# A change to a kernel

A Trainium2 kernel in raw Bass. Each change is traced through the code before it is run; then its result is given, and at the end why.

## The inputs

From the reference program:

~~~python
D_MODEL = 1024
BATCH = 1
SEQ = 512
DEPTH = 2
RET_HEADS = 4
RET_QK_DIM = D_MODEL // RET_HEADS
RET_V_DIM = 2 * RET_QK_DIM
RET_QK_W = RET_HEADS * RET_QK_DIM
RET_V_W = RET_HEADS * RET_V_DIM
RET_CHUNK = 128
ROPE_BASE = 10000.0
SB_HEADS = 16
SB_DIM = 64
SB_W = SB_HEADS * SB_DIM
SB_BLOCK = 128
D_FF = 4 * D_MODEL
N_MOD = 6
EPS = 1e-6
GN_EPS = 1e-5
IN_SPLITS = (RET_QK_W, RET_QK_W, RET_V_W, RET_V_W, SB_W, SB_W, SB_W, D_MODEL, D_MODEL)
IN_W = sum(IN_SPLITS)
kernel_name = "hybrid_retention_stickbreaking_gated_block"
_drawn_inputs = setup_inputs
def setup_inputs(seed: int = 0) -> dict:
    key = jax.random.key(seed)
    ks = jax.random.split(key, 16)
    f32 = jnp.float32
    def w(k, shape, fan_in):
        return jax.random.normal(k, shape, f32) * (fan_in ** -0.5)
    def gain(k, shape):
        return 1.0 + 0.02 * jax.random.normal(k, shape, f32)
    return {
        "x": jax.random.normal(ks[0], (BATCH, SEQ, D_MODEL), f32),
        "c": jax.random.normal(ks[1], (BATCH, D_MODEL), f32),
        "norm_mix_g": gain(ks[2], (DEPTH, D_MODEL)),
        "w_in": w(ks[3], (DEPTH, D_MODEL, IN_W), D_MODEL),
        "w_ret_out": w(ks[4], (DEPTH, RET_V_W, D_MODEL), RET_V_W),
        "w_sb_out": w(ks[5], (DEPTH, SB_W, D_MODEL), SB_W),
        "w_mix_out": w(ks[6], (DEPTH, D_MODEL, D_MODEL), D_MODEL),
        "norm_mlp_g": gain(ks[7], (DEPTH, D_MODEL)),
        "w_up": w(ks[8], (DEPTH, D_MODEL, D_FF), D_MODEL),
        "w_down": w(ks[9], (DEPTH, D_FF, D_MODEL), D_FF),
        "w_ada": w(ks[10], (DEPTH, D_MODEL, N_MOD * D_MODEL), D_MODEL),
        "b_ada": 0.02 * jax.random.normal(ks[11], (DEPTH, N_MOD * D_MODEL), f32),
        "final_g": gain(ks[12], (D_MODEL,)),
    }
def setup_inputs(seed=0):
    import zlib
    import numpy as np
    out = dict(_drawn_inputs(seed))
    spreads = {}
    factors = {'norm_mix_g': 3.283, 'norm_mlp_g': 2.876, 'final_g': 2.878}
    for name, (base, spread) in spreads.items():
        noise = np.random.default_rng([zlib.crc32(name.encode()), seed]).standard_normal(out[name].shape)
        drawn = base * np.exp(spread * noise) if base else spread * noise
        out[name] = __import__('jax').numpy.asarray(drawn.astype(out[name].dtype))
    for name, factor in factors.items():
        out[name] = (out[name] * factor).astype(out[name].dtype)
    return out
~~~

## The kernel

This version passes the check below. Parts that the changes do not touch are left out, as marked.

~~~python
import math
from contextlib import ExitStack
import numpy as np
import concourse.bass as bass
# ... lines 5 to 10 stand in the diff
TB = SEQ // P
UNIT = 256
IN_W = 11264
RET_HEADS, RET_QK, RET_V = 4, 256, 512
SB_HEADS, SB_DIM = 16, 64
SB_GROUPS = SB_HEADS * SB_DIM // UNIT
D_FF = 4096
QUARTERS = D_FF // D
MODS = 6
SHIFT1, SCALE1, GATE1, SHIFT2, SCALE2, GATE2 = range(MODS)
# ... lines 21 to 29 left out
SB_OUT = GB_LAST + 1
MIX = SB_OUT + 4
MLP = MIX + 4
# ... lines 33 to 39 left out
ADA_BATCH = 4
# ... lines 41 to 43 left out
def has_ada(layer, i, batch):
    return layer < DEPTH - 1 or i < RET_LOOPS - 1 or batch == 0
ADA_STEPS = ADA_UNITS + ADA_CREDIT
LO_CREDIT = 4
OFF = [0, 512, 1024, 896]
# ... lines 49 to 55 stand in the diff
        self.eng, self.sem, self.base, self.count = eng, sem, 0, 0
    def mark(self, ins):
        ins.then_inc(self.sem, 1)
        self.count += 1
    def settle(self):
        self.eng.wait_ge(self.sem, self.base + self.count)
    def link(self, ins):
        self.mark(ins)
        self.settle()
def hybrid_trunk(nc, x, c, norm_mix_g, w_in, w_ret_out, w_sb_out, w_mix_out, norm_mlp_g,
# ... lines 66 to 68 left out
    ds = bass.ds
    EXP_LN = "natural_log_exp_and_others"
    ctx = ExitStack()
    with ctx:
        def sb(name, shape, dt=f32):
            return ctx.enter_context(nc.sbuf_tensor(name, shape, dt))
        def sem(name):
            return ctx.enter_context(nc.semaphore(name))
        x_T = sb("x_T", [P, KT, SEQ])
        h_hi = sb("h_hi", [P, KT, SEQ], f32r)
        h_lo = sb("h_lo", [P, KT, SEQ], f32r)
        y_hi = sb("y_hi", [P, KT, SEQ], f32r)
        y_lo = sb("y_lo", [P, KT, SEQ], f32r)
        ya = sb("ya", [P, KT, SEQ])
        w_raw = sb("w_raw", [P, 2, KT, UNIT])
        w_hi = sb("w_hi", [P, 4, KT, P], f32r)
        w_lo = sb("w_lo", [P, 4, KT, P], f32r)
# ... lines 86 to 91 left out
        work = sb("work", [P, WORK])
        v_hi = nc.alloc_sbuf_tensor_at("v_hi", [P, TB, RET_V], f32r, offset=work_base + 4 * V_AT)
        p_lo = nc.alloc_sbuf_tensor_at("p_lo", [P, CAUSAL], f32r, offset=work_base + 4 * P_AT)
        ident = sb("ident", [P, P])
        ones = sb("ones", [P, P])
# ... lines 97 to 99 left out
        mod = sb("mod", [P, (DEPTH * MODS + 2) * KT])
        vecs = sb("vecs", [P, 6, KT])
        c_act = sb("c_act", [P, KT])
        one_c = sb("one_c", [P, 1])
        n_scale = sb("n_scale", [P, 2 * DEPTH * KT])
        n_shift = sb("n_shift", [P, 2 * DEPTH * KT])
        eps_c = sb("eps_c", [P, 1])
        gn_eps_c = sb("gn_eps_c", [P, 1])
        def part(at, *shape):
            n = math.prod(shape)
            assert at + n <= WORK
            v = work[:, at:at + n]
            if len(shape) == 2:
                v = v.rearrange("p (a b) -> p a b", a=shape[0])
            if len(shape) == 3:
                v = v.rearrange("p (a b c) -> p a b c", a=shape[0], b=shape[1])
            return v
# ... lines 117 to 121 left out
        x_tok = ya[:, :, :].rearrange("p a b -> p (a b)").rearrange("p (t d) -> p t d", t=TB)
# ... lines 123 to 127 left out
        rope_t = part(8192, 2, SEQ)
# ... lines 129 to 135 left out
        sb_next = part(0, 3, 1024)
        sb_now = part(3072, 3, 1024)
        terms = part(6144, 2, CAUSAL)
        gate_t = part(8704, SEQ)
        sg = part(0, KT, SEQ)
# ... lines 141 to 147 stand in the diff
        def blocks(buf, i):
            return buf[:, i, :].rearrange("p (s d) -> p s d", s=TB)
# ... lines 150 to 157 stand in the diff
        ADA_BANK = RET_BANKS[2]
        def first_sum(d):
            return ada_sum[:, d % 4, :]
        def scores_of(a):
            return att_flat[:, 3 * a * SEQ:3 * a * SEQ + CAUSAL]
        rows_in, consts_in = sem("rows_in"), sem("consts_in")
        x_in, out_stored = sem("x_in"), sem("out_stored")
        first_in = [sem(f"first_in{s}") for s in range(3)]
        ada_in = [sem("ada_in0"), sem("ada_in1")]
        ada_summed, ada_turned, ada_taken = sem("ada_summed"), sem("ada_turned"), sem("ada_taken")
        first_summed, first_turned = sem("first_summed"), sem("first_turned")
        decay_in, rope_in = sem("decay_in"), sem("rope_in")
        raw_in = [sem("raw_in0"), sem("raw_in1")]
        consts_made, vecs_turned, vecs_ready = sem("consts_made"), sem("vecs_turned"), sem("vecs_ready")
        x_turned, x_ready, x_ready_dve = sem("x_turned"), sem("x_ready"), sem("x_ready_dve")
        c_sig, c_ready, ada_done, mods_ready = sem("c_sig"), sem("c_ready"), sem("ada_done"), sem("mods_ready")
        hi_ready, lo_ready = sem("hi_ready"), sem("lo_ready")
        proj_done = sem("proj_done")
# ... lines 176 to 181 stand in the diff
        moments_ready, ret_rstd_ready, ret_normed = (
            sem("moments_ready"), sem("ret_rstd_ready"), sem("ret_normed"))
        ret_turned, ret_gated, sig_ready = sem("ret_turned"), sem("ret_gated"), sem("sig_ready")
        z_done, log_ready, sp_ready = sem("z_done"), sem("log_ready"), sem("sp_ready")
        broken, weights_exp, weights_ready = sem("broken"), sem("weights_exp"), sem("weights_ready")
        sb_done, sb_half, sb_ready = sem("sb_done"), sem("sb_half"), sem("sb_ready")
        qk_now, v_now = sem("qk_now"), sem("v_now")
        gate_used, merged_sum, merged_half, merged_ready = (
            sem("gate_used"), sem("merged_sum"), sem("merged_half"), sem("merged_ready"))
        u_ready, u_half, u_split = sem("u_ready"), sem("u_half"), sem("u_split")
        y_turned, y_stored, y_stored_dve = (
            sem("y_turned"), sem("y_stored"), sem("y_stored_dve"))
        dve_own, act_own = sem("dve_own"), sem("act_own")
# ... lines 195 to 200 left out
        def _(sp):
            bias_rows = b_ada.rearrange("l (n p) -> (l n) p", p=P)
            sp.dma_start(rows[0:bias_rows.shape[0], :], bias_rows).then_inc(rows_in, 16)
            sp.dma_start(x_tok, x.rearrange("b (t p) d -> p (b t) d", p=P)).then_inc(x_in, 16)
            for n in range(ADA_FIRST):
                if n - 3 in FIRST_ON_PE:
                    sp.wait_ge(ada_done, FIRST_ON_PE.index(n - 3) + 1)
                elif n >= 3:
                    sp.wait_ge(first_summed, FIRST_ON_DVE.index(n - 3) + 1)
# ... lines 210 to 222 left out
            for layer in range(DEPTH):
# ... lines 224 to 251 left out
                def load_quarter(pair, f):
                    for m in range(4):
                        load(pair, MLP + m, wup_v[:, l1, :, ds(f * D + m * UNIT, UNIT)])
                    for m in range(4):
                        load(pair, MLP + 4 + m, wdown_v[:, l1, ds(KT * f, KT), m * UNIT:(m + 1) * UNIT])
                for f in range(QUARTERS - 1):
# ... lines 258 to 265 stand in the diff
        def _(pool):
            pool.memset(ident[:, :], 0.0).then_inc(consts_made, 1)
            pool.memset(ones[:, :], 1.0 / D).then_inc(consts_made, 1)
# ... lines 269 to 282 left out
            pool.sem_inc(lo_ready, LO_CREDIT)
            with pool.Fori(0, UNITS // 2) as v:
                for s in range(4):
                    pool.wait_ge(hi_ready, 4 * v + s + 1)
                    for part_of in range(4):
                        ks = slice(2 * part_of, 2 * part_of + 2)
                        ins = pool.tensor_tensor(w_lo[:, s, ks, :], w_raw[:, s // 2, ks, P * (s % 2):P * (s % 2 + 1)],
                                                 w_hi[:, s, ks, :], ALU.subtract)
                    ins.then_inc(lo_ready, 1)
        @block.scalar
        def _(act):
            own = Chain(act, act_own)
# ... lines 295 to 297 left out
            act.dma_start(decay_t[40:48, 0:P], final_g.rearrange("(n p) -> n p", p=P)).then_inc(consts_in, 16)
            act.wait_ge(vecs_ready, 1)
            act.activation(c_act[:, :], vecs[:, 0, :], ACT.Sigmoid).then_inc(c_sig, 1)
# ... lines 301 to 308 stand in the diff
                    act.activation(x_T[:, k, :], att[:, k % 6, :], ACT.Copy).then_inc(x_ready, 1)
                    act.wait_ge(x_ready, k // 2 + 1)
# ... lines 311 to 351 stand in the diff
                        head = 4 * layer + 2 * i + j
                        u = 6 * j
                        for unit in (u, u + 1):
                            for half in range(2):
                                products(pair, unit, half)
# ... lines 357 to 360 left out
                        for unit in (u + 2, u + 3):
                            for half in range(2):
                                products(pair, unit, half)
                                col = UNIT * (unit - u - 2)
                                act.activation(v_hi[:, 2 * half:2 * half + 2, col:col + UNIT],
                                               proj[:, half, :].rearrange("p (a n) -> p a n", a=2),
                                               ACT.Copy).then_inc(v_half, 1)
                            for half in range(2):
                                split_weights(pair, unit + 2, half)
                        for n, j in enumerate((0, 1, 3, 2)):
                            act.wait_ge(probs_made, 4 * head + n + 1)
                            act.activation(p_hi[:, OFF[j]:OFF[j] + WID[j]], p_ret[:, OFF[j]:OFF[j] + WID[j]],
                                           ACT.Copy).then_inc(probs_half, 1)
# ... lines 374 to 406 left out
                def gate(pair, unit, half, dst, done):
# ... lines 408 to 464 left out
                for half in range(2):
                    gate(first, GB_LAST, half, sg[:, 6 + half, :], bank_free[half])
                for m in range(4):
                    for half in range(2):
# ... lines 469 to 484 stand in the diff
                            k = 2 * m + half
                            products(pair, MLP + m, half)
                            act.activation(relu_t[:, half, :], proj[:, half, :], ACT.Relu).then_inc(bank_free[half], 1)
                            act.wait_ge(u_ready, KT * (4 * layer + f) + k + 1)
# ... lines 489 to 511 stand in the diff
            pe.wait_ge(consts_made, 10)
            pe.wait_ge(rows_in, 16)
            pe.wait_ge(consts_in, 64)
            pe.transpose(att[:, 0, 0:n_rows], rows[0:n_rows, :], ident[0:n_rows, 0:n_rows])
            pe.transpose(att[:, 0, n_rows:n_rows + 6 * KT], decay_t[0:6 * KT, 0:P],
                         ident[0:6 * KT, 0:6 * KT]).then_inc(vecs_turned, 1)
# ... lines 518 to 550 left out
            def half_unit(pair, unit, j, hi, lo, tile_ready=None):
                slot = 2 * (unit % 2) + j
                pe.wait_ge(lo_ready, 4 * pair + 2 * unit + j + 1 + LO_CREDIT)
                pe.wait_ge(bank_free[j], 2 * pair + unit + 1)
                for k in range(KT):
                    if tile_ready:
                        tile_ready(k)
                    for n, (w, a) in enumerate(((w_hi, hi), (w_hi, lo), (w_lo, hi))):
                        last = pe.matmul(proj[:, j, :], w[:, slot, k, :], a[:, k, :],
                                         start=k == 0 and n == 0, stop=k == KT - 1 and n == 2)
                last.then_inc(proj_done, 1)
            def whole_unit(pair, unit, hi, lo, tile_ready=None):
                for j in range(2):
                    half_unit(pair, unit, j, hi, lo, tile_ready if j == 0 else None)
            def first_unit(pair, unit, hi, lo, tile_ready, steps):
                k0 = 0
                for step in steps:
                    for j in range(2):
                        slot = 2 * (unit % 2) + j
                        if k0 == 0:
                            pe.wait_ge(lo_ready, 4 * pair + 2 * unit + j + 1 + LO_CREDIT)
                            pe.wait_ge(bank_free[j], 2 * pair + unit + 1)
                        for k in range(k0, k0 + step):
                            if j == 0:
                                tile_ready(k)
                            for n, (w, a) in enumerate(((w_hi, hi), (w_hi, lo), (w_lo, hi))):
                                last = pe.matmul(proj[:, j, :], w[:, slot, k, :], a[:, k, :],
                                                 start=k == 0 and n == 0, stop=k == KT - 1 and n == 2)
                        if k0 + step == KT:
                            last.then_inc(proj_done, 1)
                    k0 += step
            def token_unit(pair, unit):
                slot = 2 * (unit % 2)
                pe.wait_ge(lo_ready, 4 * pair + 2 * unit + 2 + LO_CREDIT)
                for t in range(TB):
                    if t % 2 == 0:
                        pe.wait_ge(bank_free[t // 2], 2 * pair + unit + 1)
                    for k in range(KT):
                        for n, (w, a) in enumerate(((w_hi, h_hi), (w_lo, h_hi), (w_hi, h_lo))):
                            last = pe.matmul(
                                proj[:, t // 2, UNIT * (t % 2):UNIT * (t % 2 + 1)].rearrange("p (a n) -> p a n", a=2),
                                a[:, k, t * P:(t + 1) * P], w[:, slot:slot + 2, k, :],
# ... lines 593 to 615 stand in the diff
                        token_unit(pair, u + 2)
                        token_unit(pair, u + 3)
                        pe.wait_ge(qk_rotated, 2 * head + 2)
                        for j in range(TB):
# ... lines 620 to 628 left out
                        pe.wait_ge(bank_free[1], 2 * pair + u + 5)
# ... lines 630 to 641 left out
                        pe.wait_ge(ret_normed, 4 * head + TB)
# ... lines 643 to 693 left out
                def group(pair, g, at, last):
# ... lines 695 to 710 left out
                    half_unit(pair, at + 3, 1, h_hi, h_lo)
                    outputs(n + 1, 1)
                for g in range(SB_GROUPS - 1):
# ... lines 714 to 734 stand in the diff
                                      if m == half == 0 else None)
# ... lines 736 to 752 stand in the diff
            own.mark(dve.memset(eps_c[:, :], EPS))
            own.mark(dve.memset(gn_eps_c[:, :], GN_EPS))
            own.mark(dve.memset(mod[:, DEPTH * MODS * KT:(DEPTH * MODS + 2) * KT], 0.0))
            for s in range(2):
                dve.sem_inc(bank_free[s], 1)
# ... lines 758 to 762 left out
            dve.tensor_copy(vecs[:, :, :], att[:, 0, n_rows:n_rows + 6 * KT].rearrange("p (a b) -> p a b", a=6)
                            ).then_inc(vecs_ready, 1)
            dve.wait_ge(vecs_ready, 1)
            dve.wait_ge(c_sig, 1)
# ... lines 767 to 778 stand in the diff
            def weigh_rows(acc, raw, done):
                own.link(dve.tensor_scalar(acc, raw[:, 0, :], c_act[:, 0:1], None, ALU.mult))
                for k in range(1, KT):
                    ins = dve.scalar_tensor_tensor(acc, raw[:, k, :], c_act[:, k:k + 1], acc, ALU.mult, ALU.add)
                    if k < KT - 1:
                        own.link(ins)
                    else:
                        ins.then_inc(done, 1)
# ... lines 787 to 803 left out
            def scale_and_shift(layer, which):
# ... lines 805 to 809 left out
                dve.tensor_copy(n_shift[:, ds(KT * n, KT)], mod[:, ds(shift, KT)]).then_inc(mods_ready, 1)
# ... lines 811 to 813 left out
            def take_ada(layer, i, batch):
# ... lines 815 to 817 left out
                ins = dve.tensor_tensor(mod[:, at], mod[:, at], att[:, ADA_BANK, 0:2 * ADA_BATCH], ALU.add)
                ins.then_inc(ada_taken, 1)
                dve.wait_ge(ada_taken, 6 * layer + 3 * i + batch + 1)
            def products(pair, unit, half):
                dve.wait_ge(proj_done, 4 * pair + 2 * unit + half + 1)
            def taken(pair, unit, half):
# ... lines 824 to 854 stand in the diff
                        head = 4 * layer + 2 * i + h
                        u = 6 * h
                        def low_v(n):
# ... lines 858 to 862 left out
                        dve.wait_ge(rope_in, 16 * layer + 16)
                        for n in range(2):
# ... lines 865 to 872 left out
                            dve.wait_ge(bank_free[1], 2 * pair + u + n + 2)
                            dve.tensor_tensor(b, b, rot, ALU.add).then_inc(qk_rotated, 1)
# ... lines 875 to 881 left out
                        for j in (0, 1, 3, 2):
                            dve.tensor_tensor(p_ret[:, OFF[j]:OFF[j] + WID[j]], att_flat[:, OFF[j]:OFF[j] + WID[j]],
                                              decay_t[:, 0:WID[j]], ALU.mult).then_inc(probs_made, 1)
                        for n, j in enumerate((0, 1, 3, 2)):
                            dve.wait_ge(probs_half, 4 * head + n + 1)
                            ins = dve.tensor_tensor(p_lo[:, OFF[j]:OFF[j] + WID[j]], p_ret[:, OFF[j]:OFF[j] + WID[j]],
# ... lines 888 to 960 left out
                def take_qk(pair, unit):
                    taken(pair, unit, 1)
                    for part_of in (now_k, now_q):
                        ins = dve.tensor_copy(sb_now[:, part_of, :], sb_next[:, part_of, :])
                    ins.then_inc(qk_now, 1)
# ... lines 966 to 974 left out
                def group(pair, g, at, last):
                    n = 8 * layer + 2 * g
                    softplus(n)
                    for half in range(2):
                        taken(pair, at, half)
                        dve.tensor_tensor(ya[:, ds(2 * g + half, 1), :], ya[:, ds(2 * g + half, 1), :],
                                          gate_t.rearrange("p (a n) -> p a n", a=1), ALU.mult).then_inc(gate_used, 1)
# ... lines 982 to 987 left out
                    low_output(n + 1, ds(2 * g + 1, 1))
                    if not last:
                        take_v()
                for g in range(SB_GROUPS - 1):
# ... lines 992 to 998 stand in the diff
                            products(first, SB_OUT + m, half)
                            free(dve.tensor_tensor(merged_t[:, half, :], proj[:, half, :], sg[:, k, :], ALU.mult), half)
                            taken(first, SB_OUT + m, half)
                            dve.tensor_tensor(merged_t[:, half, :], merged_t[:, half, :], ya[:, k, :],
                                              ALU.add).then_inc(merged_sum, 1)
                            dve.wait_ge(merged_half, KT * layer + k + 1)
                            dve.tensor_tensor(h_lo[:, k, :], merged_t[:, half, :], h_hi[:, k, :],
                                              ALU.subtract).then_inc(merged_ready, 1)
# ... lines 1007 to 1019 stand in the diff
                                              ALU.mult).then_inc(u_ready, 1)
# ... lines 1021 to 1042 stand in the diff
    angle = inv_freq[:, None] * np.arange(SEQ, dtype=np.float32)[None, :]
    return np.stack([np.cos(angle), np.sin(angle)], axis=1).astype(np.float32)
def decay_tables():
# ... lines 1046 to 1064 left out
~~~

## The check

Each version is built for the chip and then run in the instruction-level simulator with its race detector on. The run must end, and the outputs must be finite and agree with the reference within bounds. A version can fail by a data race, a semaphore race, a deadlock, NaN or inf, wrong values, a read of memory that it has not written, or a refusal by the build. The simulator fills memory that was never written with NaN and refuses most reads of bytes that still belong to an earlier tile. The race detector takes semaphore waits and drains, with what follows from them, as order. Queue order serves between TensorE's matmuls and transposes, except in the row-tile case below; on another engine it does not order a compute instruction's write after an earlier compute instruction's read, whatever the distance. It also counts as data races, when nothing orders them, two engines on one PSUM bank and 32-partition quadrant, reads included; two matmuls from different row tiles of one tiling mode into one bank and quadrant; and two Pool instructions in which different Q7 cores both read or both write the same 16 partitions, the cores being counted from each operand's start partition. A wait on an engine's compute instruction covers its earlier compute instructions. Most reads of SBUF or PSUM bytes last written under another tensor's name are refused, padding included.

## Change 1, to the kernel above

~~~diff
--- before.py
+++ after.py
@@ -5,6 +5,7 @@
 from concourse import mybir
 P = 128
 D = 1024
+OUT_ORDER = [(t + 2 * pair, half) for pair in range(2) for half in range(2) for t in range(2)]
 SEQ = 512
 DEPTH = 2
 KT = D // P
@@ -49,7 +50,9 @@
 WID = [SEQ - P * j for j in range(TB)]
 CAUSAL = sum(WID)
 V_AT, P_AT = 2048, 6144
-BY_TILE = (1, 1, 1, 1, 1, 3)
+HALF = SEQ // 2
+HALVES = (slice(0, HALF), slice(HALF, SEQ))
+NORM_STEPS = 2 * KT
 BIG = 3.0e38
 class Chain:
     def __init__(self, eng, sem):
@@ -141,7 +144,7 @@
         merged_t = part(4096, 2, SEQ)
         relu_t = part(0, 2, SEQ)
         u_t = part(1024, 2, SEQ)
-        y_T = part(3072, KT, SEQ)
+        y_T = part(2048, KT, SEQ)
         now_k, now_v, now_q = 0, 1, 2
         def tile2(buf, i):
             return buf[:, i, :].rearrange("p (a t) -> p a t", a=2)
@@ -150,8 +153,17 @@
         proj = ctx.enter_context(nc.psum_tensor("proj", [P, 2, SEQ], f32))
         att = ctx.enter_context(nc.psum_tensor("att", [P, 6, SEQ], f32))
         att_flat = att[:, :, :].rearrange("p b n -> p (b n)")
-        at_layer = (part(6144, 2, SEQ), part(7168, SEQ), att[:, 5, :], att[:, 2:4, :])
-        at_mlp = (part(0, 2, SEQ), part(1024, SEQ), att[:, 5, :], att[:, 2:4, :])
+        at_layer = (part(6144, 2, SEQ), part(7168, SEQ))
+        at_mlp = (part(0, 2, SEQ), part(1024, SEQ))
+        TAIL_BANKS = (4, 5)
+        def rstd_of(t):
+            return att[:, t, 0:HALF]
+        def scaled(g):
+            return att[:, 2 + g % 2, 0:HALF]
+        def tail_late(j):
+            return att[:, TAIL_BANKS[j], 0:HALF]
+        def turned_out(t, half):
+            return proj[:, half, :] if t == 0 else att[:, (2, 4, 0)[t - 1] + half, :]
         RET_BANKS = [3, 4, 5, 2]
         TURNED_BANKS = [0, 1, 3, 4]
         SB_OUT_BANK = 5
@@ -176,6 +188,7 @@
         bank_free = [sem("bank_free0"), sem("bank_free1")]
         squared, sq_used, ms_done, rstd_ready = sem("squared"), sem("sq_used"), sem("ms_done"), sem("rstd_ready")
         x_normed, h_half, h_ready = sem("x_normed"), sem("h_half"), sem("h_ready")
+        tail_done, tail_added = sem("tail_done"), sem("tail_added")
         qk_rotated = sem("qk_rotated")
         scores_done, probs_ready, ret_done = sem("scores_done"), sem("probs_ready"), sem("ret_done")
         v_half, probs_made, probs_half = sem("v_half"), sem("probs_made"), sem("probs_half")
@@ -258,8 +271,7 @@
                     load_quarter(first + 4 * f, f)
                 load_quarter(first + 4 * (QUARTERS - 1), QUARTERS - 1)
             for t in range(TB):
-                sp.wait_ge(y_stored, t + 1)
-                sp.wait_ge(y_stored_dve, t + 1)
+                sp.wait_ge(y_stored_dve if t % 2 == 0 else y_stored, 2 * (t // 2 + 1))
                 sp.dma_start(out[0, t * P:(t + 1) * P, :], x_tok[:, t, :]).then_inc(out_stored, 16)
             sp.wait_ge(out_stored, 16 * TB)
         @block.gpsimd
@@ -301,8 +313,11 @@
             act.preload_act_table_set(EXP_LN)
             def square(n, k, buffers):
                 if k >= 2:
-                    act.wait_ge(sq_used, 7 * n + max(2, k - 1))
-                act.activation(buffers[0][:, k % 2, :], x_T[:, k, :], ACT.Square).then_inc(squared, 1)
+                    act.wait_ge(sq_used, 8 * n + max(2, k - 1))
+                act.activation(buffers[0][:, k % 2, :], x_T[:, k, :], ACT.Square).then_inc(squared, 1 if k < 6 else 2)
+            def square_half(n, k, t, buffers):
+                act.wait_ge(sq_used, 8 * n + k - 1)
+                act.activation(buffers[0][:, k % 2, HALVES[t]], x_T[:, k, HALVES[t]], ACT.Square).then_inc(squared, 1)
             for k in range(KT):
                 if k % 2:
                     act.wait_ge(x_turned, k + 1)
@@ -311,41 +326,68 @@
                 else:
                     act.wait_ge(x_ready_dve, k // 2 + 1)
                 square(0, k, at_layer)
-            def split_weights(pair, unit, j):
+            def split_weights(pair, unit, j, part_of=None):
                 s = unit % 2
-                act.wait_ge(raw_in[s], 16 * (pair + unit // 2 + 1))
-                act.activation(w_hi[:, 2 * s + j, :, :], w_raw[:, s, :, P * j:P * (j + 1)],
-                               ACT.Copy).then_inc(hi_ready, 1)
+                if part_of != 1:
+                    act.wait_ge(raw_in[s], 16 * (pair + unit // 2 + 1))
+                ks = slice(0, KT) if part_of is None else slice(KT // 2 * part_of, KT // 2 * (part_of + 1))
+                ins = act.activation(w_hi[:, 2 * s + j, ks, :], w_raw[:, s, ks, P * j:P * (j + 1)], ACT.Copy)
+                if part_of != 0:
+                    ins.then_inc(hi_ready, 1)
             def products(pair, unit, j):
                 act.wait_ge(proj_done, 4 * pair + 2 * unit + j + 1)
-            def norm(n, buffers):
-                rstd = buffers[2]
-                act.wait_ge(ms_done, n + 1)
-                own.link(act.activation(rstd, att[:, 0, :], ACT.Ln, bias=eps_c[:, :]))
+            def added(pair, unit, half):
+                act.wait_ge(bank_free[half], 2 * pair + unit + 2)
+            def root(n, t):
+                rstd = rstd_of(t)
+                act.wait_ge(ms_done, 2 * n + t + 1)
+                own.link(act.activation(rstd, rstd, ACT.Ln, bias=eps_c[:, :]))
                 act.activation(rstd, rstd, ACT.Exp, scale=-0.5).then_inc(rstd_ready, 1)
-            def norm_affine(n, buffers, between):
-                norm(n, buffers)
-                act.wait_ge(mods_ready, n + 1)
-                normed = buffers[3]
-                for k in range(KT):
-                    act.wait_ge(x_normed, KT * n + k + 1)
-                    act.activation(h_hi[:, k, :], normed[:, k % 2, :], ACT.Identity,
-                                   bias=n_shift[:, ds(KT * n + k, 1)]).then_inc(h_half, 1)
-                    if k in between:
-                        between[k]()
+            def high_half(n, g):
+                k, t = g % KT, g // KT
+                if g == 0:
+                    act.wait_ge(mods_ready, n + 1)
+                act.wait_ge(x_normed, NORM_STEPS * n + g + 1)
+                act.activation(h_hi[:, k, HALVES[t]], scaled(g), ACT.Identity,
+                               bias=n_shift[:, ds(KT * n + k, 1)]).then_inc(h_half, 1)
+            def tail_first(n, pair, unit, buffers):
+                for j in range(2):
+                    added(pair, unit, j)
+                    square_half(n, 6 + j, 0, buffers)
+                root(n, 0)
+                act.wait_ge(tail_added, 2 * n - 1)
+                square_half(n, 6, 1, buffers)
+            def tail_second(n, buffers):
+                act.wait_ge(tail_added, 2 * n)
+                square_half(n, 7, 1, buffers)
+            def norm_tail(n, pair, unit, buffers):
+                tail_first(n, pair, unit, buffers)
+                for g in range(NORM_STEPS):
+                    high_half(n, g)
+                    if g == 3:
+                        tail_second(n, buffers)
+                    if g == 4:
+                        root(n, 1)
+                    if g in (6, 8):
+                        products(pair, unit, (g - 6) // 2)
+                    if 6 <= g < 10:
+                        split_weights(pair, unit + 2, (g - 6) // 2, g % 2)
             def sigmoid(dst, src):
                 ins = act.activation(dst, src, ACT.Sigmoid)
                 act.preload_act_table_set(EXP_LN)
                 return ins
             for layer in range(DEPTH):
                 first = layer * LAYER_PAIRS
-                act.dma_start(rope_t, rope).then_inc(rope_in, 16)
                 if layer == 0:
+                    act.dma_start(rope_t, rope).then_inc(rope_in, 16)
                     for j in range(2):
                         split_weights(first, 0, j)
-                    norm_affine(0, at_layer, {1: lambda: split_weights(first, 1, 0), 3: lambda: split_weights(first, 1, 1)})
-                else:
-                    norm_affine(2 * layer, at_layer, {1: lambda: split_weights(first, 1, 1)})
+                    for t in range(2):
+                        root(0, t)
+                    for g in range(NORM_STEPS):
+                        high_half(0, g)
+                        if g in (1, 3):
+                            split_weights(first, 1, g // 2)
                 for i in range(RET_LOOPS):
                     pair = first + RET_PAIRS * i
                     for j in range(2):
@@ -469,16 +511,15 @@
                         act.wait_ge(merged_sum, KT * layer + 2 * m + half + 1)
                         act.activation(h_hi[:, 2 * m + half, :], merged_t[:, half, :], ACT.Copy).then_inc(merged_half, 1)
                         split_weights(first, SB_OUT + m + 2, half)
-                def added(pair, unit, half):
-                    act.wait_ge(bank_free[half], 2 * pair + unit + 2)
-                for m in range(4):
+                for m in range(3):
                     for half in range(2):
                         products(first, MIX + m, half)
-                        if (m, half) != (3, 1):
-                            split_weights(first, MIX + m + 2, half)
+                        split_weights(first, MIX + m + 2, half)
                         added(first, MIX + m, half)
                         square(2 * layer + 1, 2 * m + half, at_mlp)
-                norm_affine(2 * layer + 1, at_mlp, {1: lambda: split_weights(first, MIX + 5, 1)})
+                norm_tail(2 * layer + 1, first, MIX + 3, at_mlp)
+                if layer < DEPTH - 1:
+                    act.dma_start(rope_t, rope).then_inc(rope_in, 16)
                 def up(pair, f):
                     for m in range(4):
                         for half in range(2):
@@ -489,23 +530,29 @@
                             act.activation(y_hi[:, k, :], u_t[:, half, :], ACT.Copy).then_inc(u_half, 1)
                             split_weights(pair, MLP + m + 2, half)
                 def down(pair, last):
-                    for m in range(4):
+                    for m in range(3 if last else 4):
                         for half in range(2):
                             products(pair, MLP + 4 + m, half)
-                            if not last or m < 2 or (layer < DEPTH - 1 and (m, half) != (3, 1)):
+                            if not last or m < 2 or layer < DEPTH - 1:
                                 split_weights(pair, MLP + 4 + m + 2, half)
                             if last:
                                 added(pair, MLP + 4 + m, half)
                                 square(2 * layer + 2, 2 * m + half, at_layer)
+                    if last and layer < DEPTH - 1:
+                        norm_tail(2 * layer + 2, pair, MLP + 7, at_layer)
+                    elif last:
+                        tail_first(2 * DEPTH, pair, MLP + 7, at_layer)
+                        tail_second(2 * DEPTH, at_layer)
+                        root(2 * DEPTH, 1)
                 for f in range(QUARTERS - 1):
                     up(first + 4 * f, f)
                     down(first + 4 * f, False)
                 up(first + 4 * (QUARTERS - 1), QUARTERS - 1)
                 down(first + 4 * (QUARTERS - 1), True)
-            norm(2 * DEPTH, at_layer)
-            for t in range(TB):
-                act.wait_ge(y_turned, 2 * t + 2)
-                act.activation(x_tok[:, t, SEQ:2 * SEQ], att[:, 2 * (t % 3) + 1, :], ACT.Copy).then_inc(y_stored, 1)
+            for n, (t, half) in enumerate(OUT_ORDER):
+                if n % 2 == 1:
+                    act.wait_ge(y_turned, n + 1)
+                    act.activation(x_tok[:, t, SEQ * half:SEQ * (half + 1)], turned_out(t, half), ACT.Copy).then_inc(y_stored, 1)
         @block.tensor
         def _(pe):
             n_rows = DEPTH * MODS * KT
@@ -593,23 +640,58 @@
                                 start=k == 0 and n == 0, stop=k == KT - 1 and n == 2)
                     if t % 2:
                         last.then_inc(proj_done, 1)
-            def mean_square(n, buffers):
-                pe.wait_ge(sq_used, 7 * n + 7)
-                pe.matmul(att[:, 0, :], ones[:, :], buffers[1], start=True, stop=False)
-                pe.wait_ge(squared, KT * n + KT)
-                pe.matmul(att[:, 0, :], ones[:, :], buffers[0][:, 1, :], start=False, stop=True).then_inc(ms_done, 1)
-            def normed_ready(n):
-                return lambda k: pe.wait_ge(h_ready, KT * n + k + 1)
+            def mean_square(n, t, buffers):
+                pe.wait_ge(sq_used, 8 * n + 7 + t)
+                pe.matmul(rstd_of(t), ones[:, :], buffers[1][:, HALVES[t]], start=True, stop=False)
+                pe.wait_ge(squared, 10 * n + (8 + 2 * t if n > 0 else 10))
+                pe.matmul(rstd_of(t), ones[:, :], buffers[0][:, 1, HALVES[t]], start=False, stop=True).then_inc(ms_done, 1)
+            def tail_unit(n, pair, unit, hi, lo, buffers):
+                for t in range(2):
+                    for j in range(2):
+                        slot = 2 * (unit % 2) + j
+                        if t == 0:
+                            pe.wait_ge(lo_ready, 4 * pair + 2 * unit + j + 1 + LO_CREDIT)
+                            pe.wait_ge(bank_free[j], 2 * pair + unit + 1)
+                        dst = proj[:, j, HALVES[0]] if t == 0 else tail_late(j)
+                        for k in range(KT):
+                            if (t, j, k) == (1, 0, KT // 2):
+                                mean_square(n, 0, buffers)
+                            for m, (w, a) in enumerate(((w_hi, hi), (w_hi, lo), (w_lo, hi))):
+                                last = pe.matmul(dst, w[:, slot, k, :], a[:, k, HALVES[t]],
+                                                 start=k == 0 and m == 0, stop=k == KT - 1 and m == 2)
+                        last.then_inc(tail_done if t == 0 else proj_done, 1)
+            def normed_unit(n, pair, unit, buffers):
+                for t in range(2):
+                    k0 = 0
+                    for step in (1, 1, 1, 1, 1, 1, 1, 1) if t == 0 else (1, 1, 1, 1, 4):
+                        for j in range(2):
+                            slot = 2 * (unit % 2) + j
+                            if t == k0 == 0:
+                                pe.wait_ge(lo_ready, 4 * pair + 2 * unit + j + 1 + LO_CREDIT)
+                                pe.wait_ge(bank_free[j], 2 * pair + unit + 1)
+                            for k in range(k0, k0 + step):
+                                if j == 0:
+                                    pe.wait_ge(h_ready, NORM_STEPS * n + KT * t + k + 1)
+                                for m, (w, a) in enumerate(((w_hi, h_hi), (w_hi, h_lo), (w_lo, h_hi))):
+                                    last = pe.matmul(proj[:, j, HALVES[t]], w[:, slot, k, :], a[:, k, HALVES[t]],
+                                                     start=k == 0 and m == 0, stop=k == KT - 1 and m == 2)
+                            if t == 1 and k0 + step == KT:
+                                last.then_inc(proj_done, 1)
+                        k0 += step
+                        if n > 0 and t == 0 and k0 == 2:
+                            mean_square(n, 1, buffers)
             for layer in range(DEPTH):
                 first = layer * LAYER_PAIRS
-                mean_square(2 * layer, at_layer)
+                if layer == 0:
+                    for t in range(2):
+                        mean_square(0, t, at_layer)
                 for i in range(RET_LOOPS):
                     pair = first + RET_PAIRS * i
                     for h in range(2):
                         head = 4 * layer + 2 * i + h
                         u = 6 * h
                         if h == i == 0:
-                            first_unit(pair, u, h_hi, h_lo, normed_ready(2 * layer), BY_TILE)
+                            normed_unit(2 * layer, pair, u, at_layer)
                         else:
                             whole_unit(pair, u, h_hi, h_lo)
                         whole_unit(pair, u + 1, h_hi, h_lo)
@@ -714,21 +796,20 @@
                     group(first + 2 * g, g, SB_LOOP, False)
                 group(first, SB_GROUPS - 1, SB_LAST, True)
                 whole_unit(first, GB_LAST, h_hi, h_lo)
-                for m in range(8):
+                for m in range(7):
                     hi, lo, unit = (y_hi, y_lo, SB_OUT + m) if m < 4 else (h_hi, h_lo, SB_OUT + m)
                     tile_ready = {0: lambda k: pe.wait_ge(sb_ready, 8 * layer + k + 2),
                                   4: lambda k: pe.wait_ge(merged_ready, KT * layer + k + 1)}.get(m)
                     for half in range(2):
                         half_unit(first, unit, half, hi, lo, tile_ready if half == 0 else None)
-                mean_square(2 * layer + 1, at_mlp)
+                tail_unit(2 * layer + 1, first, MIX + 3, h_hi, h_lo, at_mlp)
                 def quarter(pair, f):
                     for m in range(4):
-                        if m == 0:
-                            first_unit(pair, MLP, h_hi, h_lo, normed_ready(2 * layer + 1), BY_TILE)
-                        for half in range(2):
-                            if m > 0:
-                                half_unit(pair, MLP + m, half, h_hi, h_lo)
-                    for m in range(4):
+                        if m == f == 0:
+                            normed_unit(2 * layer + 1, pair, MLP, at_mlp)
+                        else:
+                            whole_unit(pair, MLP + m, h_hi, h_lo)
+                    for m in range(4 if f < QUARTERS - 1 else 3):
                         for half in range(2):
                             half_unit(pair, MLP + 4 + m, half, y_hi, y_lo,
                                       (lambda k: pe.wait_ge(u_split, KT * (4 * layer + f) + k + 1))
@@ -736,17 +817,18 @@
                 for f in range(QUARTERS - 1):
                     quarter(first + 4 * f, f)
                 quarter(first + 4 * (QUARTERS - 1), QUARTERS - 1)
-            mean_square(2 * DEPTH, at_layer)
-            for t in range(TB):
-                for half in range(2):
-                    bank = 2 * (t % 3) + half
-                    if t == 3:
-                        pe.wait_ge(y_stored if half else y_stored_dve, 1)
-                    for k in range(4 * half, 4 * half + 4):
-                        pe.wait_ge(x_normed, KT * 2 * DEPTH + k + 1)
-                        last = pe.transpose(att[:, bank, P * (k % 4):P * (k % 4 + 1)], y_T[:, k, P * t:P * (t + 1)],
-                                            ident[:, :])
-                    last.then_inc(y_turned, 1)
+                tail_unit(2 * layer + 2, first + 4 * (QUARTERS - 1), MLP + 7, y_hi, y_lo, at_layer)
+            n = 2 * DEPTH
+            for i, (t, half) in enumerate(OUT_ORDER):
+                if i == 2:
+                    mean_square(n, 1, at_layer)
+                if (t, half) == (3, 1):
+                    pe.wait_ge(x_normed, NORM_STEPS * n + NORM_STEPS)
+                for k in range(4 * half, 4 * half + 4):
+                    pe.wait_ge(x_normed, NORM_STEPS * n + KT * (t // 2) + k + 1)
+                    last = pe.transpose(turned_out(t, half)[:, P * (k % 4):P * (k % 4 + 1)], y_T[:, k, P * t:P * (t + 1)],
+                                        ident[:, :])
+                last.then_inc(y_turned, 1)
         @block.vector
         def _(dve):
             own = Chain(dve, dve_own)
@@ -767,12 +849,17 @@
             dve.tensor_tensor(c_act[:, :], c_act[:, :], vecs[:, 0, :], ALU.mult).then_inc(c_ready, 1)
             def add_square(n, k, buffers):
                 if 1 <= k <= KT - 2:
-                    dve.wait_ge(squared, KT * n + k + 1)
+                    dve.wait_ge(squared, 10 * n + (k + 1 if k < 6 else 8))
                     if k >= 2:
-                        dve.wait_ge(sq_used, 7 * n + k)
+                        dve.wait_ge(sq_used, 8 * n + k)
                     sq, sq_sum = buffers[0], buffers[1]
                     dve.tensor_tensor(sq_sum, sq[:, 0, :] if k == 1 else sq_sum, sq[:, k % 2, :],
-                                      ALU.add).then_inc(sq_used, 2 if k == 1 else 1)
+                                      ALU.add).then_inc(sq_used, 2 if k in (1, 6) else 1)
+            def add_last_square(n, t, buffers):
+                dve.wait_ge(squared, 10 * n + 7 + 2 * t)
+                dve.wait_ge(sq_used, 8 * n + 6 + t)
+                sq_sum = buffers[1][:, HALVES[t]]
+                dve.tensor_tensor(sq_sum, sq_sum, buffers[0][:, 0, HALVES[t]], ALU.add).then_inc(sq_used, 1)
             def copy_x(k):
                 dve.wait_ge(x_turned, k + 1)
                 dve.tensor_copy(x_T[:, k, :], att[:, k % 6, :]).then_inc(x_ready_dve, 1)
@@ -824,31 +911,65 @@
                 dve.wait_ge(bank_free[half], 2 * pair + unit + 2)
             def free(ins, half):
                 ins.then_inc(bank_free[half], 1)
-            def norm(n, buffers):
-                dst = buffers[3]
-                dve.wait_ge(mods_ready, n + 1)
-                dve.wait_ge(rstd_ready, n + 1)
-                for k in range(KT + 1):
-                    if k < KT:
-                        if k >= 2:
-                            dve.wait_ge(h_ready, KT * n + k - 1)
-                        dve.scalar_tensor_tensor(dst[:, k % 2, :], x_T[:, k, :], n_scale[:, ds(KT * n + k, 1)],
-                                                 buffers[2], ALU.mult, ALU.mult).then_inc(x_normed, 1)
-                    if k >= 1:
-                        dve.wait_ge(h_half, KT * n + k)
-                        dve.scalar_tensor_tensor(h_lo[:, k - 1, :], dst[:, (k - 1) % 2, :],
-                                                 n_shift[:, ds(KT * n + k - 1, 1)], h_hi[:, k - 1, :],
-                                                 ALU.add, ALU.subtract).then_inc(h_ready, 1)
             def add_to_x(pair, unit, half, k, gate_col):
                 products(pair, unit, half)
                 free(dve.scalar_tensor_tensor(x_T[:, k, :], proj[:, half, :], mod[:, ds(gate_col + k, 1)],
                                               x_T[:, k, :], ALU.mult, ALU.add), half)
+            def add_tail(n, j, t, pair, unit, gate_col):
+                gate, x = mod[:, ds(gate_col + 6 + j, 1)], x_T[:, 6 + j, HALVES[t]]
+                if t == 0:
+                    dve.wait_ge(tail_done, 2 * n - 1 + j)
+                    free(dve.scalar_tensor_tensor(x, proj[:, j, HALVES[0]], gate, x, ALU.mult, ALU.add), j)
+                else:
+                    products(pair, unit, j)
+                    dve.scalar_tensor_tensor(x, tail_late(j), gate, x, ALU.mult, ALU.add).then_inc(tail_added, 1)
+            def scale_step(n, g):
+                k, t = g % KT, g // KT
+                if k == 0:
+                    dve.wait_ge(rstd_ready, 2 * n + t + 1)
+                if g >= 2:
+                    dve.wait_ge(h_ready, NORM_STEPS * n + g - 1)
+                dve.scalar_tensor_tensor(scaled(g), x_T[:, k, HALVES[t]], n_scale[:, ds(KT * n + k, 1)],
+                                         rstd_of(t), ALU.mult, ALU.mult).then_inc(x_normed, 1)
+            def low_step(n, g):
+                k, t = g % KT, g // KT
+                dve.wait_ge(h_half, NORM_STEPS * n + g + 1)
+                dve.scalar_tensor_tensor(h_lo[:, k, HALVES[t]], scaled(g), n_shift[:, ds(KT * n + k, 1)],
+                                         h_hi[:, k, HALVES[t]], ALU.add, ALU.subtract).then_inc(h_ready, 1)
+            def norm(n, between):
+                dve.wait_ge(mods_ready, n + 1)
+                for g in range(NORM_STEPS + 1):
+                    if g < NORM_STEPS:
+                        scale_step(n, g)
+                    if g in between:
+                        between[g]()
+                    if g >= 1:
+                        low_step(n, g - 1)
+            def norm_tail(n, pair, unit, gate_col, buffers, last=False):
+                add_square(n, 5, buffers)
+                add_tail(n, 0, 0, pair, unit, gate_col)
+                add_last_square(n, 0, buffers)
+                add_tail(n, 1, 0, pair, unit, gate_col)
+                between = {0: lambda: add_tail(n, 0, 1, pair, unit, gate_col),
+                           2: lambda: add_last_square(n, 1, buffers),
+                           3: lambda: add_tail(n, 1, 1, pair, unit, gate_col)}
+                if not last:
+                    norm(n, between)
+                else:
+                    for g in range(NORM_STEPS):
+                        k, t = g % KT, g // KT
+                        if k == 0:
+                            dve.wait_ge(rstd_ready, 2 * n + t + 1)
+                        dve.scalar_tensor_tensor(y_T[:, k, HALVES[t]], x_T[:, k, HALVES[t]], vecs[:, 5, k:k + 1],
+                                                 rstd_of(t), ALU.mult, ALU.mult).then_inc(x_normed, 1)
+                        if g in between:
+                            between[g]()
             for layer in range(DEPTH):
                 first = layer * LAYER_PAIRS
                 dve.sem_inc(ada_summed, ADA_CREDIT)
                 if layer == 0:
                     scale_and_shift(0, 0)
-                norm(2 * layer, at_layer)
+                    norm(0, {})
                 for i in range(RET_LOOPS):
                     pair = first + RET_PAIRS * i
                     for h in range(2):
@@ -992,7 +1113,7 @@
                     group(first + 2 * g, g, SB_LOOP, False)
                 group(first, SB_GROUPS - 1, SB_LAST, True)
                 gates = MODS * KT * layer
-                for m in range(8):
+                for m in range(7):
                     for half in range(2):
                         k = 2 * (m % 4) + half
                         if m < 4:
@@ -1007,13 +1128,13 @@
                         else:
                             add_square(2 * layer + 1, k - 1, at_mlp)
                             add_to_x(first, SB_OUT + m, half, k, gates + KT * GATE1)
-                norm(2 * layer + 1, at_mlp)
+                norm_tail(2 * layer + 1, first, MIX + 3, gates + KT * GATE1, at_mlp)
                 def quarter(pair, f, last):
                     for m in range(4):
                         for half in range(2):
                             k = 2 * m + half
                             n = KT * (4 * layer + f) + k
-                            if last:
+                            if last and layer < DEPTH - 1:
                                 dve.memset(ya[:, k, :], 0.0)
                             taken(pair, MLP + m, half)
                             dve.tensor_tensor(u_t[:, half, :], relu_t[:, half, :], relu_t[:, half, :],
@@ -1021,22 +1142,21 @@
                             dve.wait_ge(u_half, n + 1)
                             dve.tensor_tensor(y_lo[:, k, :], u_t[:, half, :], y_hi[:, k, :],
                                               ALU.subtract).then_inc(u_split, 1)
-                    for m in range(4):
+                    for m in range(3 if last else 4):
                         for half in range(2):
                             k = 2 * m + half
                             if last:
                                 add_square(2 * layer + 2, k - 1, at_layer)
                             add_to_x(pair, MLP + 4 + m, half, k, gates + KT * GATE2)
+                    if last:
+                        norm_tail(2 * layer + 2, pair, MLP + 7, gates + KT * GATE2, at_layer, layer == DEPTH - 1)
                 for f in range(QUARTERS - 1):
                     quarter(first + 4 * f, f, False)
                 quarter(first + 4 * (QUARTERS - 1), QUARTERS - 1, True)
-            dve.wait_ge(rstd_ready, 2 * DEPTH + 1)
-            for k in range(KT):
-                dve.scalar_tensor_tensor(y_T[:, k, :], x_T[:, k, :], vecs[:, 5, k:k + 1], at_layer[2],
-                                         ALU.mult, ALU.mult).then_inc(x_normed, 1)
-            for t in range(TB):
-                dve.wait_ge(y_turned, 2 * t + 1)
-                dve.tensor_copy(x_tok[:, t, 0:SEQ], att[:, 2 * (t % 3), :]).then_inc(y_stored_dve, 1)
+            for n, (t, half) in enumerate(OUT_ORDER):
+                if n % 2 == 0:
+                    dve.wait_ge(y_turned, n + 1)
+                    dve.tensor_copy(x_tok[:, t, SEQ * half:SEQ * (half + 1)], turned_out(t, half)).then_inc(y_stored_dve, 1)
 def rope_tables():
     half = RET_QK // 2
     inv_freq = np.power(np.float32(10000.0), -np.arange(half, dtype=np.float32) / np.float32(half))
~~~

### Trace

1. Hunks in order.
- `OUT_ORDER`: output order (0,0),(1,0),(0,1),(1,1),(2,0),(3,0),(2,1),(3,1). `BY_TILE` becomes `HALVES`, `NORM_STEPS`=16.
- `y_T` moves to work columns 2048..6144. rstd moves to att banks 0/1, scaled values stay in banks 2/3, late tail products go to 4/5, output turns to proj and att.
- New `tail_done` (PE) and `tail_added` (DVE).
- SP's output waits become alternating counts of 2.
- ACT: half squares, partial `split_weights`, `root`, `high_half`, `norm_tail`; the rope reload moves to after the first MLP norm.
- PE: `mean_square` per half, `tail_unit`, `normed_unit`, new output loop.
- DVE: `add_last_square`, `add_tail`, `scale_step`, `low_step`, `norm_tail`, last memset of `ya` dropped, new output copies.

2. Do the square counts agree? For n=0, `squared` gets six 1s and two 2s, 10 in all. `sq_used` gets 2 at k=1, 1 each for k=2..5, 2 at k=6: 8. `add_square(0,6)` waits for 8, which square 6 reaches. PE waits for 7+t and 10. For n=1: squares 0..5 reach 16, then halves (6,0),(7,0),(6,1),(7,1) give 17..20. `add_last_square` waits for 17 and 19, `mean_square` for 18 and 20. `sq_used` goes 14 after k=5, then 15, 16; PE waits for 15 and 16. Every number is met by the intended write.

3. Are the square buffers overwritten early? `square_half` with k=6 waits for `8 * n + 5`, the add of k=4, the last reader of slot 0; k=7 waits for the add of k=5. The halves are disjoint columns. The sum is chained by `sq_used, 8 * n + 6 + t`. No gap appears.

4. Tail at n=1, pair `first`, unit MIX+3. PE does t=0 for j=0,1 into proj columns 0..255, marking `tail_done` 1, 2. Then t=1 goes into att 4, with `mean_square(1,0)` in the middle (k=4), then att 5. Can PE stall there for ever? It needs sq_used 15 and squared 18. DVE needs squared 16 and 17 and tail_done 1 and 2. ACT needs `bank_free` from `add_tail(...,0)`. None needs PE past t=0.

5. Continue n=1. ACT `root(1,0)` raises rstd_ready to 3. DVE does scale 0, then `add_tail(0,1)` on proj_done j=0, so tail_added=1, and ACT makes (6,1). DVE scale 2 waits h_ready 17, which needs high half 0; ACT reaches it after (6,1). After scale 3, `add_tail(1,1)` gives tail_added 2; ACT has done high halves 0..3 and waits for exactly that, then makes (7,1). High half 4 follows, and root(1,1) needs PE's `mean_square(n,1)`, which PE reaches after only h_ready 18. DVE scale 8 then gets rstd_ready 4. There is no cycle. For n=4 PE emits two turns needing x_normed 65..68, then the same mean square; DVE's earlier steps need nothing from these turns, and ACT goes straight through.

6. At n=1 the MIX input is h itself. Does `high_half` overwrite what `tail_unit` still reads? Steps 0..7 write columns 0..255. They follow x_normed, which DVE raises after waiting tail_done 2, so both t=0 products have read these columns. The t=1 products read 256..511 only. Steps 8..15 follow `add_tail(1,1)` and its proj_done, so the second half is also free. `low_step` on h_lo follows the same DVE waits.

7. PSUM accumulation: `normed_unit` starts columns 256..511 in a proj bank after columns 0..255 ended. The PSUM page says a start clears bits of the whole bank, not data, so the finished half stays. The interleaved j groups lie in different banks, and the mean squares in banks 0 and 1.

8. Bank conflicts in the norm: scale g writes bank 2+g%2 while ACT may read the other. Scale g waits for h_ready of step g-2, which followed ACT's read and DVE's own low read. PE writes bank 1 while DVE reads bank 0. DVE reads bank 4 after proj_done j=0 while PE writes bank 5. Each vector instruction takes at most one PSUM tensor input, such as rstd, scaled or `tail_late`; all are fp32, so the operands are legal.

9. Same-engine read after write on x_T: scale 6 reads what `add_tail(0,0)` wrote; rstd_ready depends on ACT having seen bank_free. Scale 14 and 15 read the late adds; rstd_ready for t=1 depends on tail_added through the squares. Ordered by waits rather than queue order.

10. Weights: `split_weights` of unit+2 at g=6..9 follows `products(pair, unit, 0)` and then 1, whose proj_done comes only after t=1. hi_ready rises on part 1 only, so four per pair remain. MIX+5 and, for the next layer, MLP+9 are split once per half; MLP+8 at m=2. The old code also split unit MLP+9 before its norm, so its load never depended on the later `ada_summed` credit.

11. bank_free: only the t=0 add frees, once per half and unit, before proj_done. Next unit's proj columns then have no reader, since t=1 never used proj. proj_done stays in j order. The counts hold.

12. Rope: the reload goes to work 8192..9216 in layer 0's MLP. Printed MLP buffers end at 2048, and the squares use 6144..7680. Earlier readers of `gate_t` and rope are DVE's, which ACT has waited past through x_normed. DVE's layer-1 wait for 32 has its increment. Where `decay_t` lies is left out.

13. `y_T` at 2048..6144 misses the squares at 6144, which are still live while DVE writes it. Relu and u buffers lie below 2048.

14. Output banks: (0,*) uses proj 0/1, freed by the t=0 adds. (1,*) uses att 2/3. (2,0) writes bank 4 after x_normed 73, which is after both late reads. (3,0) writes bank 0 after 73, past all uses of rstd 0. (3,1) writes bank 1 after x_normed 80, past rstd 1. DVE copies t=0,2, ACT t=1,3, on y_turned n+1. SP waits 2, 2, 4, 4 on the right engine. `x_tok` is fully written for each t, so the dropped memset is not missed.

15. Start-up: x turns use banks 0..5, with k=6,7 in banks 0 and 1; squared 10 covers their copies before the mean squares. Does another early reader use bank 1? The first-modulation code on PE and DVE is left out. Layer 1's scale and shift must already precede the old norm on DVE; with nothing between, the earlier call still finds it. Whether left-out lines wait on the renumbered h_ready or x_normed cannot be seen.

16. No fault is found in the printed lines. The riskiest new access is ACT's and DVE's rewrite of h columns 0..255 while PE is still in the tail product; `dve.wait_ge(tail_done, 2 * n - 1 + j)` closes it. The forecast is a pass, with residual doubt over unseen start-up banks and counts.

Verdict before the run: it passes the check (chance of passing: 83 in 100).

### Result

The version passed the check. It also gave the right result on a Trainium2 chip.

## Why change 1 passed

A near version failed with a data race:

~~~text
RaceCondition: Single-core race (core 0)
READ(work) without proper synchronization with prior op WRITE(work) which is Activation instruction #17, but this READ is only synchronized with Activation instructions through #15.
Prior Instruction I-625 : ACT Activation out=[dt.float32@work_set+6656:[[9216, 128], [1, 512]]] in=[dt.float32@x_T_set+3584:[[4096, 128], [1, 512]], 0, 1, 0] func=ActivationFunctionType.Square  update:S[squared]+=2
[cut]
~~~

From that version to this one:

~~~diff
--- before.py
+++ after.py
@@ -164,5 +164,5 @@
             return att[:, TAIL_BANKS[j], 0:HALF]
         def turned_out(t, half):
-            return proj[:, half, :] if t in (0, 3) else att[:, (2, 4)[t - 1] + half, :]
+            return proj[:, half, :] if t == 0 else att[:, (2, 4, 0)[t - 1] + half, :]
         RET_BANKS = [3, 4, 5, 2]
         TURNED_BANKS = [0, 1, 3, 4]
@@ -272,6 +272,5 @@
                 load_quarter(first + 4 * (QUARTERS - 1), QUARTERS - 1)
             for t in range(TB):
-                sp.wait_ge(y_stored, t + 1)
-                sp.wait_ge(y_stored_dve, t + 1)
+                sp.wait_ge(y_stored_dve if t % 2 == 0 else y_stored, 2 * (t // 2 + 1))
                 sp.dma_start(out[0, t * P:(t + 1) * P, :], x_tok[:, t, :]).then_inc(out_stored, 16)
             sp.wait_ge(out_stored, 16 * TB)
@@ -645,5 +644,5 @@
                 pe.wait_ge(sq_used, 8 * n + 7 + t)
                 pe.matmul(rstd_of(t), ones[:, :], buffers[1][:, HALVES[t]], start=True, stop=False)
-                pe.wait_ge(squared, 10 * n + 8 + 2 * t)
+                pe.wait_ge(squared, 10 * n + (8 + 2 * t if n > 0 else 10))
                 pe.matmul(rstd_of(t), ones[:, :], buffers[0][:, 1, HALVES[t]], start=False, stop=True).then_inc(ms_done, 1)
             def tail_unit(n, pair, unit, hi, lo, buffers):
@@ -824,7 +823,6 @@
                 if i == 2:
                     mean_square(n, 1, at_layer)
-                if t == 3:
-                    for e in (y_stored_dve, y_stored):
-                        pe.wait_ge(e, 2)
+                if (t, half) == (3, 1):
+                    pe.wait_ge(x_normed, NORM_STEPS * n + NORM_STEPS)
                 for k in range(4 * half, 4 * half + 4):
                     pe.wait_ge(x_normed, NORM_STEPS * n + KT * (t // 2) + k + 1)
~~~

The weak place is the second matmul of `mean_square`, which reads slot 1 of the square buffer.

At n=0 squares are whole: `1 if k < 6 else 2` takes `squared` to 6 after k=5, 8 after k=6 and 10 after k=7. At n=1 the halves (6,0), (7,0), (6,1), (7,1) give 17 to 20, so `10 * n + 8 + 2 * t` names the square of k=7 for each half. At n=0, t=0, that expression is 8, which k=6 already reaches, and `sq_used` at 7 also shows only the k=6 add. `8 + 2 * t if n > 0 else 10` waits for k=7.

The near message fits: the write goes to `work_set+6656`, which is 6144+512, slot 1, and reads `x_T_set+3584`, which is 7·512, k=7, with `squared` += 2. It names the Activation write but cuts off the reader; only `mean_square` reads the square of k=7, and its t=1 matmul already waited for 10, so the reader is the t=0 matmul on `buffers[0][:, 1, HALVES[0]]`.

The deciding rule comes from the code's counts and from the check's statement that semaphore waits order accesses.

The trace in hindsight. The forecast was right. Step 2 decided it: it recounted `squared` to 10 at n=0 and noted that PE "waits for 7+t and 10". It did not say why 8 would be too low, and step 16 named `tail_done` as the riskiest place instead.

Step 10 is false where it says "The old code also split unit MLP+9 before its norm": half 0 only; half 1 was split inside the next layer's norm by `{1: lambda: split_weights(first, 1, 1)}`.

Step 15 is not exact where it says "squared 10 covers their copies before the mean squares": the first matmul into bank 0 is issued before the wait for `squared` 10, and its `sq_used` wait, met by the k=6 add, already covers the k=6 copy.

Steps 12 and 15 rest on left-out lines: `decay_t`, the early bank readers, layer 1's scale and shift, and unseen waits. The pass settles these for the simulator only; for the chip, one correct result is shown.

To carry over. Where whole-tile steps raise a semaphore by 2 and half-tile steps by 1, recount each consumer's wait for both forms, and check which write reaches the waited value.
